# A change to a kernel

A Trainium2 kernel in Tile. Each change is traced through the code before it is run; then its result is given, and at the end why.

## The inputs

From the reference program:

~~~python
D_MODEL = 1024
BATCH = 1
SEQ = 1024
DEPTH = 1
SSD_HEADS = 16
SSD_HEAD_DIM = 64
SSD_WIDTH = SSD_HEADS * SSD_HEAD_DIM
SSD_GROUPS = 2
SSD_STATE = 128
CONV_WIDTH = 4
CHUNK = 128
CONV_CH = SSD_WIDTH + 2 * SSD_GROUPS * SSD_STATE
ATT_HEADS = 16
ATT_HEAD_DIM = 64
ATT_WIDTH = ATT_HEADS * ATT_HEAD_DIM
Q_BLOCK = 128
MIX_WIDTH = SSD_WIDTH + ATT_WIDTH
IN_SIZES = (SSD_WIDTH, CONV_CH, SSD_HEADS, ATT_WIDTH, ATT_WIDTH, ATT_WIDTH, ATT_HEADS)
IN_WIDTH = sum(IN_SIZES)
D_FF = 4 * D_MODEL
EPS = 1e-5
kernel_name = "hymba_ssd_fox_sqrelu_block"
_first_inputs = setup_inputs
_narrow_inputs = setup_inputs
~~~

The reference program's inputs, by name, type and shape:

~~~text
x: float32 [1, 1024, 1024]
norm_mix_w: float32 [1, 1024]
w_in: float32 [1, 1024, 5664]
conv_w: float32 [1, 4, 1536]
conv_b: float32 [1, 1536]
dt_bias: float32 [1, 16]
a_log: float32 [1, 16]
d_skip: float32 [1, 16]
ssd_norm_w: float32 [1, 1024]
f_bias: float32 [1, 16]
w_out: float32 [1, 2048, 1024]
norm_mlp_w: float32 [1, 1024]
w_up: float32 [1, 1024, 4096]
w_down: float32 [1, 4096, 1024]
norm_final_w: float32 [1024]
~~~

## The kernel

This version passes the check below. Parts that the changes do not touch are left out, as marked.

~~~python
from collections import deque
from contextlib import ExitStack
import concourse.bass as bass
import concourse.tile as tile
from concourse import mybir
from concourse._compat import with_exitstack
from concourse.masks import make_identity
F32 = mybir.dt.float32
F32R = mybir.dt.float32r
BF16 = mybir.dt.bfloat16
AF = mybir.ActivationFunctionType
ALU = mybir.AluOpType
AX = mybir.AxisListType
P = 128
T = 1024
D = 1024
NK = D // P
NT = T // P
SSD_W = 1024
NH = 16
HD = 64
GW = 512
GH = 8
COL_Z = 0
COL_X = 1024
COL_B = 2048
COL_C = 2304
COL_DT = 2560
COL_Q = 2576
COL_K = 3600
COL_V = 4624
COL_F = 5648
FF = 4096
NF = FF // P
EPS = 1e-5
NEG = -1e30
FLOOR = -3e38
STAG = 5
VLAG = 4
# ... lines 40 to 59 left out
):
# ... lines 61 to 67 left out
    kept = set()
    class Ordered:
        def __init__(self, engine, key):
            self.engine, self.key = engine, key
        def __getattr__(self, op):
            call = getattr(self.engine, op)
            def run(*args, **kw):
                i = call(*args, **kw)
                if self.key in kept:
                    tc.keep_in_program_order(i)
                return i
            return run
    ve, ac, gp, te, sy = (
        Ordered(e, k)
        for e, k in ((nc.vector, "v"), (nc.scalar, "a"), (nc.gpsimd, "g"), (nc.tensor, "t"), (nc.sync, "s"))
    )
    cp = ctx.enter_context(tc.tile_pool(name="cp", bufs=1))
    mp = ctx.enter_context(tc.tile_pool(name="mp", bufs=1))
    sp = ctx.enter_context(tc.tile_pool(name="sp", bufs=2))
    dp = ctx.enter_context(tc.tile_pool(name="dp", bufs=1, space=bass.MemoryType.DRAM))
    pp = ctx.enter_context(tc.tile_pool(name="pp", bufs=1, space=bass.MemoryType.PSUM))
    BUFS = {"hT": 16, "ws": 2, "w": 6, "q": 12, "v": 4, "p": 4, "p0": 4, "t": 6, "y": 2, "vt": 1}
    PBUFS = {"d": 2, "s": 3, "t": 2, "v": 1}
    def sb(tag, shape, dt, name):
        return mp.tile(shape, dt, name=name, tag=tag, bufs=BUFS[tag])
    def small(shape, tag, name, bufs=4):
        return sp.tile(shape, F32, name=name, tag=tag, bufs=bufs)
    def ps(tag, name):
        return pp.tile([P, 512], F32, name=name, tag=tag, bufs=PBUFS[tag])
    def r32(ap):
        return ap.bitcast(F32)
    xts = []
    def xload(tt):
        xt = sb("q", [P, D], F32, f"x{tt}")
        sy.dma_start(out=xt, in_=xin[tt * P:(tt + 1) * P, :])
        xts.append(xt)
# ... lines 104 to 106 left out
    sy.dma_start(out=mraw, in_=norm_mix_w.rearrange("o (c p) -> (o c) p", p=P))
    ident = cp.tile([P, P], F32, name="ident")
# ... lines 109 to 116 left out
    causal = cp.tile([P, 512], BF16, name="causal")
    ve.memset(causal[:, 0:384], 0.0)
    ve.tensor_copy(causal[:, 384:512], maskf)
    warm = cp.tile([P, 1], F32, name="warm")
    ve.memset(warm, 0.0)
    ac.activation(warm, warm, AF.Exp)
    prm = cp.tile([P, 84], F32, name="prm")
# ... lines 124 to 126 left out
    def conv_wt(j, ct):
        return prm[:, j * 12 + ct:j * 12 + ct + 1]
    def conv_bs(ct):
        return prm[:, 48 + ct:49 + ct]
    def mixw(k):
        return prm[:, 76 + k:77 + k]
    def ssdw(k):
        return prm[:, 60 + k:61 + k]
    def mlpw(k):
        return prm[:, 68 + k:69 + k]
    mhalf = cp.tile([P, 1], F32, name="mhalf")
    ve.memset(mhalf, -0.5)
    def rstd_of(ss, n, name, eps=EPS):
        v = small([P, 1], "rs_v", f"v_{name}")
        gp.tensor_scalar(out=v, in0=ss, scalar1=1.0 / n, scalar2=eps, op0=ALU.mult, op1=ALU.add)
        gp.tensor_tensor(out=v, in0=v, in1=mhalf, op=ALU.pow)
        return v
    def wload(src, name):
        ws = sb("ws", [P, NK, P], F32, f"ws_{name}")
        if not isinstance(src, (list, tuple)):
            src = [(src, 0, P)]
        for s, a, b in src:
            sy.dma_start(out=ws[:, :, a:b], in_=s)
        return ws
    def wsplit(ws, name, th="w", tl="w"):
        wh = sb(th, list(ws.shape), F32R, f"wh_{name}")
        wl = sb(tl, list(ws.shape), F32R, f"wl_{name}")
        m = ws.shape[1] // 2
        for ix in ((slice(None), slice(0, m)), (slice(None), slice(m, 2 * m))):
            gp.tensor_scalar(out=wh[ix], in0=ws[ix], scalar1=1.0, scalar2=1.0, op0=ALU.mult, op1=ALU.mult)
            ve.tensor_tensor(out=wl[ix], in0=ws[ix], in1=r32(wh[ix]), op=ALU.subtract)
        return wh, wl
    def wcols(w, c0, n=P):
        return w[:, c0:c0 + n].rearrange("(k p) c -> p k c", p=P)
# ... lines 161 to 173 left out
    hh = [sb("hT", [P, T], F32R, f"hh{k}") for k in range(NK)]
    hl = [sb("hT", [P, T], F32R, f"hl{k}") for k in range(NK)]
    junk = sb("p", [P, D], F32, "xsq")
    def xscale(tt, by):
        xt = xts[tt]
        ss = small([P, 1], "ss1", f"ss_x{tt}")
        ac.activation(junk, xt, AF.Square, accum_out=ss)
        rs = rstd_of(ss, D, f"x{tt}")
        by.tensor_scalar(out=xt, in0=xt, scalar1=rs, scalar2=1.0, op0=ALU.mult, op1=ALU.mult)
    def xturn(pr, k2):
        pt = ps(("s", "t")[k2 % 2], f"nt_x_{pr}_{k2}")
        for kk in range(2):
# ... lines 186 to 189 left out
        parts = []
# ... lines 191 to 196 left out
        for k, src, dh in parts:
# ... lines 198 to 201 left out
    v_t = sb("p0", [P, NT, 32], F32, "g_v")
    def gates():
        g3 = [P, NT, 32]
        def row(ap):
            return ap.unsqueeze(1).to_broadcast(g3)
        e_t = sb("p0", g3, F32, "g_e")
        ve.scalar_tensor_tensor(out=e_t, in0=v_t, scalar=-1.0, in1=v_t, op0=ALU.mult, op1=ALU.max)
        ac.activation(e_t, e_t, AF.Exp, scale=-1.0)
        s_t = sb("p0", g3, F32, "g_s")
        ve.tensor_scalar_add(s_t, e_t, 2.0)
        ve.reciprocal(s_t, s_t)
        ve.tensor_tensor(out=s_t, in0=s_t, in1=e_t, op=ALU.mult)
        s2_t = sb("p0", g3, F32, "g_s2")
        ve.tensor_tensor(out=s2_t, in0=s_t, in1=s_t, op=ALU.mult)
# ... lines 216 to 221 left out
        ve.scalar_tensor_tensor(out=l_t, in0=l_t, scalar=2.0, in1=s_t, op0=ALU.add, op1=ALU.mult)
        ve.scalar_tensor_tensor(out=s_t, in0=v_t, scalar=0.0, in1=l_t, op0=ALU.max, op1=ALU.add)
# ... lines 224 to 227 left out
        ve.tensor_tensor(out=v_t, in0=s_t, in1=row(hdec), op=ALU.mult)
        sp_t = cp.tile([P, NT, NH], F32, name="g_sp")
# ... lines 230 to 237 left out
    yT_d = dp.tile([2 * SSD_W, T], F32, name="yT_d")
    def mm(out, lhsT, rhs, start=True, stop=True):
        te.matmul(out, lhsT, rhs, start=start, stop=stop)
    def tr(out, in_, idn):
        te.transpose(out, in_, idn)
# ... lines 243 to 248 left out
    def push(prep, body):
        queue.append([list(prep) if prep else [], body])
    def after(n, fn):
        later.append([tick[0] + n, fn])
    def run_later(until):
        due = sorted((x for x in later if x[0] <= until), key=lambda x: x[0])
        later[:] = [x for x in later if x[0] > until]
        for _, fn in due:
            fn()
    def ahead():
        for job in list(queue)[:look[0]]:
            if job[0]:
                job[0].pop(0)()
                return
    def fill(n):
        while n > 0:
            if cur[0] is None:
                if not queue:
                    run_later(1 << 60)
                    return
                job = queue.popleft()
                while job[0]:
                    job[0].pop(0)()
                cur[0] = job[1]()
            try:
                next(cur[0])
                n -= 1
                tick[0] += 1
                run_later(tick[0])
                if tick[0] % every[0] == 0:
                    ahead()
            except StopIteration:
                cur[0] = None
    def drain():
        fill(1 << 30)
    def proj_mm(wh, wl, name, done):
        for th in range(2):
            pd = ps("d", f"pj_{name}_{th}")
            n = 0
            for k in range(NK):
                for a, b in ((wh, hh), (wh, hl), (wl, hh)):
                    mm(pd, a[:, k, :], b[k][:, th * 512:(th + 1) * 512], n == 0, n == 3 * NK - 1)
                    n += 1
                    if n < 3 * NK:
                        yield
            done(th, pd)
            yield
    low = [ve]
    def split_pieces(load, name, w, tag="w", tail=None):
        st = {}
        def first():
            st["s"] = load()
        def half(hf):
            src = st["s"]
            n = src.shape[-1]
# ... lines 304 to 325 left out
    def prep_cols(src, name, w):
        return split_pieces(lambda: wload(src, name), name, w)
    def xbc_job(ct, name, res):
        w = []
        def body():
            raw = sb("p", [P, T], F32, f"raw_{name}")
            def done(th, pd):
                ac.copy(raw[:, th * 512:(th + 1) * 512], pd)
# ... lines 334 to 338 left out
            def tap(s):
                ve.scalar_tensor_tensor(
                    out=acc[:, s:], in0=raw[:, :T - s], scalar=conv_wt(3 - s, ct), in1=acc[:, s:],
                    op0=ALU.mult, op1=ALU.add,
                )
            def last():
                o = sb("q", [P, T], F32, f"xbc_{name}")
                ac.activation(raw, acc, AF.Tanh)
                ve.scalar_tensor_tensor(out=o, in0=raw, scalar=1.0, in1=acc, op0=ALU.add, op1=ALU.mult)
                res[name[:-1] if name[0] != "x" else name[2:]] = o
# ... lines 349 to 379 left out
    def xbc_jobs(g):
        res = {}
        xbc_job(8 + g, f"b{g}", res)
        xbc_job(10 + g, f"c{g}", res)
        xbc_job(4 * g, f"x{g}0", res)
        bc_job(g, res)
        for i in range(1, 4):
            xbc_job(4 * g + i, f"x{g}{i}", res)
        return res
    gw = sb("t", [P, NK, 32], F32, "gw")
    def z_weights(g, cb, nm0, w, gate=False):
# ... lines 391 to 393 left out
        for k0 in range(0, NK, nk):
            m = min(nk, NK - k0)
            nm = f"z{g}_{cb}_{nm0}_{k0}"
            rows = win[k0 * P:(k0 + m) * P]
            def load(rows=rows, nm=nm, m=m):
                ws = sb("p" if gate else "ws", [P, m, 256], F32, f"ws{nm}")
                sy.dma_start(out=ws, in_=wcols(rows, c0, 256))
                return ws
            prep += split_pieces(load, nm, w, "q" if gate and k0 else "w", gw[:, k0:k0 + m, :] if gate else None)
        return prep
    def z_job(g, cb, tts, z, w=None, gate=False):
        prep = None
        nk = 3 if gate else 4
# ... lines 407 to 435 left out
    def hb3(ap):
        return ap.unsqueeze(2).to_broadcast([P, GH, HD])
    def ssd_scan(g, res, z, nfill, pre):
# ... lines 439 to 441 left out
        eb, xd, py_in = {}, {}, {}
        def decay(c, step=0):
            e = sb("p", [P, GH, P], F32, f"eb{g}_{c}")
            sy.dma_start(out=e, in_=cum_d[h0:h0 + GH, c * P:(c + 1) * P].partition_broadcast(P))
            eb[c] = e
            def heads(i0, i1):
                for h in range(i0, i1):
                    cs = tq["cum"][:, c, h0 + h:h0 + h + 1]
                    ac.activation(e[:, h, :], e[:, h, :], AF.Relu, scale=-1.0, bias=cs)
            def expo():
                ac.activation(e, e, AF.Exp, scale=-1.0)
            def times():
                ve.tensor_tensor(
                    out=e, in0=e, in1=cbm[:, c, :].unsqueeze(1).to_broadcast([P, GH, P]), op=ALU.mult
                )
# ... lines 457 to 478 left out
        def put(c):
            yf = py_in.pop(c)
            py = ps("v", f"py{g}_{c}")
            for i in range(4):
                tr(py[:, i * P:(i + 1) * P], yf[:, i * P:(i + 1) * P], ident)
            yt = sb("p0", [P, 4, P], F32, f"yt{g}_{c}")
            ac.copy(yt.rearrange("p i t -> p (i t)"), py)
            sy.dma_start(
                out=yT_d[g * GW:(g + 1) * GW, c * P:(c + 1) * P].rearrange("(i p) t -> p i t", p=P), in_=yt
            )
# ... lines 489 to 519 left out
                t2 = sb("p0", [P, GH, HD], F32, f"yo{nm}")
# ... lines 521 to 531 left out
            yf = sb("p0", [P, GW], F32, f"y{nm}")
# ... lines 533 to 545 left out
    def qk_job(h):
# ... lines 547 to 561 left out
                def dup(o, i):
                    gp.tensor_scalar(
                        out=o, in0=r32(i), scalar1=1.0, scalar2=1.0, op0=ALU.mult, op1=ALU.mult
                    )
                def kpart():
                    ac.copy(k1[64:128, s], pd[64:128])
                    ve.tensor_tensor(
                        out=k2[0:64, s], in0=pd[64:128], in1=r32(k1[64:128, s]), op=ALU.subtract
                    )
# ... lines 571 to 581 left out
        )
    def v_job(pr):
        w = []
        def body():
            v2 = [sb("v", [P, NT, P], F32R, f"v{pr}_{a}") for a in range(2)]
            vts = []
            def done(hf, pd):
                vt = sb("vt", [P, 512], F32, f"vt{pr}_{hf}")
                ac.copy(vt, pd)
                vts.append(vt)
# ... lines 592 to 596 left out
                def split(a):
                    src = p3[:, :, a * HD:(a + 1) * HD]
                    dh = v2[a][:, hf * 4:hf * 4 + 4, 0:HD]
                    dl = v2[a][:, hf * 4:hf * 4 + 4, HD:P]
                    ac.copy(dh, src)
                    ve.tensor_tensor(out=dl, in0=src, in1=r32(dh), op=ALU.subtract)
# ... lines 603 to 617 left out
        nm = f"{h}_{i}"
# ... lines 619 to 626 left out
        last = b == nb - 1
# ... lines 628 to 665 left out
    def tp_step(h, g, j):
        i0 = max(0, j - 4 * g)
        w0 = i0 * P
        tp = ps("t", f"tp{h}_{g}_{j}")
        for ii in range(i0, 4):
            tr(tp[:, ii * P:(ii + 1) * P], scores[h, 4 * g + ii][:, j * P:(j + 1) * P], ident)
        ph = sb("t", [P, 512], F32R, f"ph{h}_{g}_{j}")
        pl = sb("t", [P, 512], F32R, f"pl{h}_{g}_{j}")
        ac.copy(ph[:, w0:], tp[:, w0:])
        ve.tensor_tensor(out=pl[:, w0:], in0=tp[:, w0:], in1=r32(ph[:, w0:]), op=ALU.subtract)
        turned[h, g, j] = ph, pl, w0
# ... lines 677 to 693 left out
    def s_cost(h, i, b):
        w = min((i + 1) * P - b * 512, 512)
        return 2 * max(w, 256)
    EG = 4
    h1 = {}
    def oproj_jobs(eg, row=None):
        w = []
        prep = []
        for e in range(EG):
            ee = eg * EG + e
            def load(ee=ee):
                ws = sb("ws", [P, D], F32, f"wso{ee}")
                sy.dma_start(out=ws, in_=wout[ee * P:(ee + 1) * P, :])
                return ws
# ... lines 708 to 710 left out
        def yload(th, e):
            ee = eg * EG + e
            yr[th, e] = sb("ws", [P, 512], F32, f"yr{ee}_{th}")
            sy.dma_start(out=yr[th, e], in_=yT_d[ee * P:(ee + 1) * P, th * 512:(th + 1) * 512])
# ... lines 715 to 737 left out
        def ytag(th, e):
            if eg == 0:
                return "hT"
            if eg < EG - 1 or th == 0:
                return "vp"[th]
            return "t" if e < 3 else "y"
# ... lines 744 to 786 left out
    sy.dma_start(out=gw[:, :, 0:16], in_=wcols(win, COL_DT, 16))
    sy.dma_start(out=gw[:, :, 16:32], in_=wcols(win, COL_F, 16))
    xload(4)
    xload(5)
    dskip = cp.tile([P, NH], F32, name="dskip")
    sy.dma_start(out=dskip, in_=d_skip[0].partition_broadcast(P))
    hbias = cp.tile([P, 32], F32, name="hbias")
    sy.dma_start(out=hbias[:, 0:16], in_=dt_bias[0].partition_broadcast(P))
    sy.dma_start(out=hbias[:, 16:32], in_=f_bias[0].partition_broadcast(P))
    xload(6)
    xload(7)
    hsgn = cp.tile([P, 32], F32, name="hsgn")
    ve.memset(hsgn[:, 0:16], 1.0)
    ve.memset(hsgn[:, 16:32], -1.0)
    hdec = cp.tile([P, 32], F32, name="hdec")
    ve.memset(hdec[:, 16:32], -1.0)
    sy.dma_start(out=hdec[:, 0:16], in_=a_log[0].partition_broadcast(P))
    praw = sb("t", [76, P], F32, "praw")
    sy.dma_start(out=praw[0:48], in_=conv_w.rearrange("o j (c p) -> (o j c) p", p=P))
    sy.dma_start(out=praw[48:60], in_=conv_b.rearrange("o (c p) -> (o c) p", p=P))
    sy.dma_start(out=praw[60:68], in_=ssd_norm_w.rearrange("o (c p) -> (o c) p", p=P))
    sy.dma_start(out=praw[68:76], in_=norm_mlp_w.rearrange("o (c p) -> (o c) p", p=P))
# ... lines 809 to 823 left out
    for pr in range(4):
# ... lines 825 to 860 left out
    cum_d = dp.tile([16, T], F32, name="cum_d")
    sy.dma_start(out=cum_d, in_=cum_t[0:16])
    cq_d = dp.tile([16, 4, T], F32, name="cq_d")
    ck_d = dp.tile([16, 4, T], F32, name="ck_d")
# ... lines 865 to 867 left out
    ve.tensor_tensor(out=c2, in0=c_t, in1=r32(c1), op=ALU.subtract)
    onr = sb("q", [32, T], F32R, "g_onr")
    ve.tensor_scalar(out=onr, in0=c_t, scalar1=0.0, scalar2=1.0, op0=ALU.mult, op1=ALU.add)
    sy.dma_start(out=cq_d[:, 0, :], in_=r32(c1[16:32]))
    sy.dma_start(out=cq_d[:, 1, :], in_=r32(onr[16:32]))
    sy.dma_start(out=cq_d[:, 2, :], in_=r32(c2[16:32]))
    sy.dma_start(out=cq_d[:, 3, :], in_=r32(onr[16:32]))
# ... lines 875 to 878 left out
    sy.dma_start(out=ck_d[:, 0, :], in_=r32(onr[16:32]))
    sy.dma_start(out=ck_d[:, 1, :], in_=r32(n1[16:32]))
    sy.dma_start(out=ck_d[:, 2, :], in_=r32(onr[16:32]))
    sy.dma_start(out=ck_d[:, 3, :], in_=r32(n2[16:32]))
    ce_d = dp.tile([16, NT], F32, name="ce_d")
# ... lines 884 to 886 left out
    cdb = cp.tile([P, NH, NT], F32, name="cdb")
# ... lines 888 to 895 left out
    for nm in ("cum", "ecum", "dec"):
        tq[nm] = cp.tile([P, NT, NH], F32, name=f"tq_{nm}")
# ... lines 898 to 946 left out
    def width(h, g, j):
        return 512 - P * max(0, j - 4 * g)
    own = {}
    for n, st in enumerate(steps):
# ... lines 951 to 955 left out
        own[st] = c
    target = sum(own[st] for st in steps if st[0] == 3) / 12 + 3072
    debt = 0.0
    tp_step(*steps[0])
    for n, st in enumerate(steps):
        h, g, j = st
        if g == 0 and j == 0:
            if h + 2 < NH:
# ... lines 964 to 969 left out
        if n + 1 < len(steps):
            tp_step(*steps[n + 1])
        debt += max(0.0, target - own[st])
        units = plan.get(st, ())
        total = int(debt / 512)
        debt -= 512 * total
        seq = [("s", u) for u in units]
        if j == 4 * g + 3:
            seq = [("v", st)] + seq + [None]
        else:
            seq = seq + [("v", st)]
        parts = len(seq)
        for k, unit in enumerate(seq):
            fill(total * (k + 1) // parts - total * k // parts)
            if unit is not None:
                (s_bank if unit[0] == "s" else pv_step)(*unit[1])
    kept.discard("t")
    drain()
    for eg in range(1, EG - 1):
        oproj_jobs(eg)
    h1_d = dp.tile([T, D], F32, name="h1_d")
    HK = NK // 2
    gq = {m: [None] * HK for m in ("b11", "b21", "b22", "t1", "t2", "t3", "t4")}
    nts, sq_ss = {}, {}
    def gtile(m, k):
        o = sb("hT" if m in ("b11", "b21", "t1", "t2") else "q", [P, 2, 512], F32R, f"g_{m}_{k}")
        gq[m][k] = o
        return o
    def parts(o, src, low_by):
        ac.copy(o[:, 0], src)
        low_by.tensor_tensor(out=o[:, 1], in0=src, in1=r32(o[:, 0]), op=ALU.subtract)
    def norm_row(tt, dh):
        if tt < NT - 1 and dh == 0:
            return
        if tt not in nts:
            nts[tt] = sb("ws" if tt in (4, 5) else "p", [P, D], F32, f"hn{tt}")
            sq_ss[tt] = small([P, 2], "ss3", f"ss_m{tt}", 8)
        nt, ss = nts[tt], sq_ss[tt]
        if tt == NT - 1:
            sl = slice(dh * 512, (dh + 1) * 512)
            ac.activation(nt[:, sl], h1[tt][:, sl], AF.Square, accum_out=ss[:, dh:dh + 1])
            if dh == 0:
                return
            gp.tensor_tensor(out=ss[:, 0:1], in0=ss[:, 0:1], in1=ss[:, 1:2], op=ALU.add)
        else:
            ac.activation(nt, h1[tt], AF.Square, accum_out=ss[:, 0:1])
        rs = rstd_of(ss[:, 0:1], D, f"m{tt}")
        ve.tensor_scalar_mul(nt, h1[tt], rs)
        sy.dma_start(out=h1_d[tt * P:(tt + 1) * P, :], in_=h1[tt])
    def quarter(m, k, pt, w):
        o = gtile(m, k)
        ac.activation(o[:, 0, :], pt, AF.Copy, scale=w)
        ve.scalar_tensor_tensor(
            out=o[:, 1, :], in0=pt, scalar=w, in1=r32(o[:, 0, :]), op0=ALU.mult, op1=ALU.subtract
        )
    cc, ta = {}, {}
    def left(j):
        k, i = j // 2, j % 2
        kk = k + HK * i
        if i == 0:
            cc[k] = sb("q", [P, 2, 512], F32, f"cc{k}")
        pt = ps("ttv"[j % 3], f"nt_l{kk}")
        for ti in range(4):
            tr(pt[:, ti * P:(ti + 1) * P], nts[ti][:, kk * P:(kk + 1) * P], ident)
        quarter(("b11", "b21")[i], k, pt, mlpw(kk))
        ac.activation(cc[k][:, i, :], pt, AF.Copy, scale=mlpw(kk))
    p12, p22 = {}, {}
    def right_turn(k, hf):
        if k % 2 == 0:
            p12[k // 2, hf] = ps("t", f"nt_r{k}_{hf}")
        if hf == 0:
            p22[k] = ps("sssv"[k], f"nt_r{k + HK}")
        for ti in range(2):
            c0 = (k % 2) * 256 + ti * P
            tr(p12[k // 2, hf][:, c0:c0 + P], nts[4 + 2 * hf + ti][:, k * P:(k + 1) * P], ident)
        for ti in range(2):
            c0 = hf * 256 + ti * P
            kk = k + HK
            tr(p22[k][:, c0:c0 + P], nts[4 + 2 * hf + ti][:, kk * P:(kk + 1) * P], ident)
    def right_sums(k, hf):
        sl = slice(hf * 256, (hf + 1) * 256)
        src = p12[k // 2, hf][:, (k % 2) * 256:(k % 2) * 256 + 256]
        if hf == 0:
            ta[k] = sb("q", [P, 2, 512], F32, f"ta{k}")
        ve.scalar_tensor_tensor(
            out=ta[k][:, 0, sl], in0=src, scalar=mlpw(k), in1=cc[k][:, 0, sl], op0=ALU.mult, op1=ALU.subtract
        )
        ac.activation(cc[k][:, 0, sl], src, AF.Copy, scale=mlpw(k))
        ve.scalar_tensor_tensor(
            out=ta[k][:, 1, sl], in0=p22[k][:, sl], scalar=mlpw(k + HK), in1=ta[k][:, 0, sl],
            op0=ALU.mult, op1=ALU.subtract,
        )
    NPAIR = NF // 2
    U = [P, 2, HK, P]
    uraw, uop = {}, {}
    def up_load(p):
        uraw[p] = []
        for hf in range(2):
            ws = sb("v", [P, HK, 2 * P], F32, f"ws_up{p}_{hf}")
            sy.dma_start(out=ws, in_=wcols(wup[hf * 512:(hf + 1) * 512], p * 2 * P, 2 * P))
            uraw[p].append(ws)
    def up_split(p, m, thrift=False):
        k1, k2 = uraw[p]
        a11, a21, a12, a22 = k1[:, :, 0:P], k1[:, :, P:], k2[:, :, 0:P], k2[:, :, P:]
        ops = uop.setdefault(p, {"a11": a11, "a12": a12, "a22": a22})
        def add(m, x, y, op, by, into=None):
            ops[m] = sb("p0", [P, HK, P], F32, f"us_{m}_{p}") if into is None else into
            by.tensor_tensor(out=ops[m], in0=x, in1=y, op=op)
        if m == "s1" and (thrift or "s1" not in ops):
            add("s1", a21, a22, ALU.add, gp)
        elif m == "s2":
            add("s1", a21, a22, ALU.add, gp)
            add("s2", ops["s1"], a11, ALU.subtract, gp, ops["s1"] if thrift else None)
        elif m == "s3":
            add("s3", a11, a21, ALU.subtract, gp)
        elif m == "s4":
            add("s4", a12, ops["s2"], ALU.subtract, gp if thrift else ve, ops["s2"] if thrift else None)
        o = sb("w", U, F32R, f"uo_{m}_{p}")
        parts(o, ops[m], ve)
        ops[m + "o"] = o
    def up_mm(bank, p, m, b, first):
        o = uop[p][m + "o"]
        n = 0
        for k in range(HK):
            g = gq[b][k]
            for x, y in ((0, 0), (0, 1), (1, 0)):
                n += 1
                te.matmul(
                    bank, o[:, x, k, :], g[:, y, :], start=first and n == 1, stop=n == 3 * HK,
                    skip_group_check=True,
                )
    uc_d = [dp.tile([P, 4, 7, P], F32, name=f"uc_d{p}") for p in range(NPAIR)]
    UM = ("a11", "s1", "s3", "s2", "a12", "s4", "a22")
    def v3(ap):
        return ap.rearrange("p (i t) -> p i t", t=P)
    class Up:
        def __init__(self, p, tags="dst"):
            self.p, self.tags = p, tags
            self.bank, self.st = {}, {}
            self.u3 = None
        def prod(self, c, m, b):
            first = c not in self.bank
            if first:
                self.bank[c] = ps(self.tags["abc".index(c)], f"pu_{c}{self.p}")
            up_mm(self.bank[c], self.p, m, b, first)
            return self.bank[c]
        def view(self, m):
            n = UM.index(m)
            j = n // 2
            if j not in self.st:
                self.st[j] = sb(("p", "p", "ws")[(3 * self.p + j) % 3], [P, 4, 2, P], F32, f"uc{self.p}_{j}")
            return self.st[j][:, :, n % 2, :]
        def tmp(self, nm):
            return sb("t", [P, 512], F32, f"u{nm}_{self.p}")
        def p1(self):
            a = self.prod("a", "a11", "b11")
            self.t1 = sb(("y", "y", "vt")[self.p % 3], [P, 512], F32, f"ut1_{self.p}")
            ac.copy(self.t1, a)
        def p2(self):
            a = self.prod("a", "a12", "b21")
            v = self.view("a11")
            ac.activation(v, v3(a), AF.Relu)
            ac.activation(v, v, AF.Square)
        def p6(self):
            b = self.prod("b", "s2", "t2")
            self.u2 = self.tmp("u2")
            ve.tensor_tensor(out=self.u2, in0=b, in1=self.t1, op=ALU.add)
        def third(self, bank):
            if self.u3 is None:
                self.u3 = self.tmp("u3")
                ve.tensor_tensor(out=self.u3, in0=bank, in1=self.half, op=ALU.add)
            else:
                ve.tensor_tensor(out=self.u3, in0=bank, in1=self.u3, op=ALU.add)
                ac.activation(self.u3, self.u3, AF.Relu)
                ac.activation(self.u3, self.u3, AF.Square)
        def p7(self):
            self.half = self.t1
            self.third(self.prod("b", "s3", "t3"))
        def p5(self):
            self.half = self.t1
            self.third(self.prod("c", "s1", "t1"))
        def p4(self):
            b = self.prod("b", "a22", "t4")
            v = self.view("a12")
            ve.tensor_tensor(out=v, in0=v3(b), in1=v3(self.t1), op=ALU.add)
            ac.activation(v, v, AF.Relu)
            ac.activation(v, v, AF.Square)
        def p3(self):
            c = self.prod("c", "s4", "b22")
            u2 = self.u2
            ve.tensor_tensor(out=u2, in0=c, in1=u2, op=ALU.add)
            ac.activation(u2, u2, AF.Relu)
            ac.activation(u2, u2, AF.Square)
            a21, a22, view = v3(u2), v3(self.u3), self.view
            gp.tensor_tensor(out=view("s3"), in0=view("a11"), in1=a21, op=ALU.subtract)
            gp.tensor_tensor(out=view("s1"), in0=a21, in1=a22, op=ALU.add)
            gp.tensor_tensor(out=view("s2"), in0=view("s1"), in1=view("a11"), op=ALU.subtract)
            gp.tensor_tensor(out=view("s4"), in0=view("a12"), in1=view("s2"), op=ALU.subtract)
            d = uc_d[self.p]
            for j in range(3):
                sy.dma_start(out=d[:, :, 2 * j:2 * j + 2, :], in_=self.st[j])
            sy.dma_start(out=d[:, :, 6, :], in_=a22)
    OP = {"p1": "a11", "p2": "a12", "p6": "s2", "p7": "s3", "p5": "s1", "p4": "a22", "p3": "s4"}
    ups = {}
    def row(tt, dh):
        norm_row(tt, dh)
        if dh == 1 and tt == 3:
            for p in range(2):
                up_load(p)
            for j in range(2 * HK):
                after(24 + 5 * j, lambda j=j: left(j))
            for n, (p, m) in enumerate(((0, "a11"), (1, "a11"), (0, "a12"), (1, "a12"), (0, "s2"), (1, "s2"))):
                after(34 + 9 * n, lambda p=p, m=m: up_split(p, m, True))
            for k in range(HK):
                after(72 + 5 * k, lambda k=k: (right_turn(k, 0), right_sums(k, 0)))
    oproj_jobs(EG - 1, row)
    fill(2 * (EG - 2) * NT * 3 * EG + NT * 3 * EG)
    kept.add("t")
    drain()
    for p in range(2):
        ups[p] = Up(p, "dts")
    ups[0].p1()
    ups[1].p1()
    for k in range(HK):
        right_turn(k, 1)
    for k in range(HK):
        right_sums(k, 1)
        parts(gtile("t2", k), ta[k][:, 1, :], ve)
    ups[0].p2()
    ups[1].p2()
    ups[0].p6()
    ups[1].p6()
    tb = {}
    for k in range(HK):
        tb[k] = sb("t", [P, 512], F32, f"tb{k}_3")
        ve.scalar_tensor_tensor(
            out=tb[k], in0=p22[k], scalar=mlpw(k + HK), in1=cc[k][:, 0, :], op0=ALU.mult, op1=ALU.subtract
        )
        parts(gtile("t3", k), tb[k], ve)
        if k < 2:
            up_split(k, "s3", True)
    for k in range(HK):
        parts(gtile("t1", k), ta[k][:, 0, :], ve)
        tb[k] = sb("t", [P, 512], F32, f"tb{k}_4")
        gp.tensor_tensor(out=tb[k], in0=cc[k][:, 1, :], in1=ta[k][:, 1, :], op=ALU.subtract)
    ups[0].p7()
    ups[1].p7()
    for k in range(HK):
        quarter("b22", k, p22[k], mlpw(k + HK))
    for p in range(2):
        up_split(p, "s1", True)
    ups[0].p5()
    ups[1].p5()
    for k in range(HK):
        parts(gtile("t4", k), tb[k], gp)
    for m, pr in (("a22", "p4"), ("s4", "p3")):
        for p in range(2):
            up_split(p, m, True)
        for p in range(2):
            getattr(ups[p], pr)()
    kept.discard("t")
    for p in range(2, NPAIR - 2):
        up_load(p)
        u = Up(p)
        for m in ("p1", "p6", "p2", "p7", "p5", "p4", "p3"):
            up_split(p, OP[m])
            getattr(u, m)()
    tails = [Up(p) for p in (NPAIR - 2, NPAIR - 1)]
    for u in tails:
        up_load(u.p)
    for m in ("p1", "p2", "p6", "p5", "p7", "p4", "p3"):
        for u in tails:
            up_split(u.p, OP[m], True)
        for u in tails:
            getattr(u, m)()
    CP = 2
    NCH = NPAIR // CP
    draw, dop, us_in = {}, {}, {}
    acc = {}
    wring = ["hT"] * 14 + ["w"] * 6 + ["hT"] * 2
    uring = ["q"] * 4 + ["p"] * 4 + ["ws"] * 2
    nd, nu = [0], [0]
    def down_load(p):
        draw[p] = []
        for f in range(2):
            ws = sb("v", [P, D], F32, f"wsd{p}_{f}")
            sy.dma_start(out=ws, in_=wdown[(2 * p + f) * P:(2 * p + f + 1) * P, :])
            draw[p].append(ws)
    def down_split(p):
        f1, f2 = draw[p]
        b11, b12, b21, b22 = f1[:, 0:512], f1[:, 512:], f2[:, 0:512], f2[:, 512:]
        src = {"b11": b11, "b21": b21, "b22": b22}
        def add(m, x, y, op):
            src[m] = sb("t", [P, 512], F32, f"ds_{m}_{p}")
            gp.tensor_tensor(out=src[m], in0=x, in1=y, op=op)
        def out(m):
            o = sb(wring[nd[0] % len(wring)], [P, 2, 512], F32R, f"do_{m}_{p}")
            nd[0] += 1
            if p < CP:
                parts(o, src[m], ve)
            else:
                hb = ps("s", f"hb_{m}_{p}")
                ac.copy(hb.bitcast(F32R), src[m])
                ac.copy(o[:, 0], src[m])
                ve.tensor_tensor(out=o[:, 1], in0=src[m], in1=hb, op=ALU.subtract)
            dop[p, m] = o
        out("b11")
        add("t1", b12, b11, ALU.subtract)
        out("t1")
        add("t3", b22, b12, ALU.subtract)
        out("t3")
        add("t2", b22, src["t1"], ALU.subtract)
        out("t2")
        out("b21")
        out("b22")
        add("t4", b21, src["t2"], ALU.subtract)
        out("t4")
    def down_in(c, i):
        for a, b in ((0, 4), (4, 7)):
            for p in range(c * CP, (c + 1) * CP):
                o = sb(uring[nu[0] % len(uring)], [P, 2, b - a, P], F32R, f"ui{p}_{i}_{a}")
                nu[0] += 1
                sy.dma_start(out=r32(o[:, 1]), in_=uc_d[p][:, i, a:b])
                ac.copy(o[:, 0], r32(o[:, 1]))
                gp.tensor_tensor(out=o[:, 1], in0=r32(o[:, 1]), in1=r32(o[:, 0]), op=ALU.subtract)
                us_in[p, i, a // 4] = o
    def down_mm(c, i):
        last = c == NCH - 1
        def prod(bank, m, b, first):
            j = UM.index(m)
            n, total = 0, 3 * CP
            for p in range(c * CP, (c + 1) * CP):
                w = dop[p, b]
                u = us_in[p, i, j // 4]
                for x, y in ((0, 0), (0, 1), (1, 0)):
                    n += 1
                    te.matmul(
                        bank, u[:, x, j % 4, :], w[:, y, :], start=first and n == 1,
                        stop=n == total, skip_group_check=True,
                    )
        def read(bank, dst):
            ve.tensor_tensor(out=dst, in0=dst, in1=bank, op=ALU.add)
        h11, h12 = h1[i][:, 0:512], h1[i][:, 512:]
        h21, h22 = h1[i + 4][:, 0:512], h1[i + 4][:, 512:]
        nm = f"{c}_{i}"
        ba = ps("d", f"pn_a{nm}")
        prod(ba, "a11", "b11", True)
        read(ba, h11)
        bb = ps("t", f"pn_b{nm}")
        prod(bb, "s1", "t1", True)
        read(bb, h22)
        bc = ps("d", f"pn_c{nm}")
        prod(bc, "s3", "t3", True)
        read(bc, h22)
        prod(ba, "s2", "t2", False)
        if c == 0:
            acc[i] = sb("p0", [P, 512], F32, f"acc{i}")
            ac.copy(acc[i], ba)
        else:
            read(ba, acc[i])
        if last:
            for dst in (h22, h12, h21):
                gp.tensor_tensor(out=dst, in0=dst, in1=acc[i], op=ALU.add)
        bd = ps("v", f"pn_d{nm}")
        prod(bd, "a12", "b21", True)
        read(bd, h11)
        prod(bb, "s4", "b22", False)
        read(bb, h12)
        if last:
            final(i)
        prod(bc, "a22", "t4", False)
        read(bc, h21)
        if last:
            final(i + 4)
    def final(tt):
        sq = sb("hT", [P, D], F32, f"fsq{tt}")
        ss = small([P, 2], "ss2", f"ss_f{tt}")
        for hf in (1, 0) if tt >= 4 else (0, 1):
            sl = slice(hf * 512, (hf + 1) * 512)
            ac.activation(sq[:, sl], h1[tt][:, sl], AF.Square, accum_out=ss[:, hf:hf + 1])
        gp.tensor_tensor(out=ss[:, 0:1], in0=ss[:, 0:1], in1=ss[:, 1:2], op=ALU.add)
        rs = rstd_of(ss[:, 0:1], D, f"f{tt}")
        for hf in range(2):
            sl = slice(hf * 512, (hf + 1) * 512)
            if hf == 0 or tt == NT - 1:
                ve.scalar_tensor_tensor(
                    out=sq[:, sl], in0=h1[tt][:, sl], scalar=rs, in1=wfb[:, sl], op0=ALU.mult, op1=ALU.mult
                )
            else:
                ac.activation(sq[:, sl], h1[tt][:, sl], AF.Copy, scale=rs)
                gp.tensor_tensor(out=sq[:, sl], in0=sq[:, sl], in1=wfb[:, sl], op=ALU.mult)
            (sy, ac)[hf if tt == NT - 1 else 0].dma_start(out=yout[tt * P:(tt + 1) * P, sl], in_=sq[:, sl])
    for p in range(CP):
        down_load(p)
        down_split(p)
    h1 = {}
    for i in range(4):
        if i < 2:
            down_in(0, i)
        for tt in (i, i + 4):
            h1[tt] = sb("q", [P, D], F32, f"h1b_{tt}")
            sy.dma_start(out=h1[tt], in_=h1_d[tt * P:(tt + 1) * P, :])
    wfb = None
    slots = [(c, i) for c in range(NCH) for i in range(4)]
    for n, (c, i) in enumerate(slots):
        if c + 1 < NCH and i % 2 == 0:
            down_load((c + 1) * CP + i // 2)
        if wfb is None and c == NCH - 1:
            wfb = sb("v", [P, D], F32, "wfb")
            sy.dma_start(out=wfb, in_=norm_final_w.partition_broadcast(P))
        down_mm(c, i)
        if n + 2 < len(slots):
            down_in(*slots[n + 2])
        if c + 1 < NCH and i % 2 == 1:
            down_split((c + 1) * CP + i // 2)
_INS = [
    "x", "norm_mix_w", "w_in", "conv_w", "conv_b", "dt_bias", "a_log", "d_skip", "ssd_norm_w",
    "f_bias", "w_out", "norm_mlp_w", "w_up", "w_down", "norm_final_w",
]
_OUTS = [((1, 1024, 1024), "float32")]
def kernel(**inputs):
# ... lines 1391 to 1397 left out
    for name in _INS:
        a = _np.ascontiguousarray(inputs[name])
        arrays[f"in_{name}_dram"] = a
        args.append(
            nc.dram_tensor(f"in_{name}_dram", a.shape, _mybir.dt.from_np(a.dtype), kind="ExternalInput").ap()
        )
    for i, (shape, dtype) in enumerate(_OUTS):
        dt = _mybir.dt.from_np(_np.dtype(dtype))
        args.append(nc.dram_tensor(f"out_{i}_dram", shape, dt, kind="ExternalOutput").ap())
# ... lines 1407 to 1412 left out
~~~

## The check

Each version is built for the chip and then run in the instruction-level simulator with its race detector on. The run must end, and the outputs must be finite and agree with the reference within bounds. A version can fail by a data race, a semaphore race, a deadlock, NaN or inf, wrong values, a read of memory that it has not written, or a refusal by the build. The simulator fills memory that was never written with NaN and refuses most reads of bytes that still belong to an earlier tile. Tile gives a tile its slot at its first write; tiles of one tag take their slots in the order in which the code first writes them, while other ready work may be reordered; a deadlock over slots is found when the kernel is built. The race detector takes semaphore waits and drains, with what follows from them, as order. Queue order serves between TensorE's matmuls and transposes, except in the row-tile case below; on another engine it does not order a compute instruction's write after an earlier compute instruction's read, whatever the distance. It also counts as data races, when nothing orders them, two engines on one PSUM bank and 32-partition quadrant, reads included; two matmuls from different row tiles of one tiling mode into one bank and quadrant; and two Pool instructions in which different Q7 cores both read or both write the same 16 partitions, the cores being counted from each operand's start partition. A wait on an engine's compute instruction covers its earlier compute instructions. Most reads of SBUF or PSUM bytes last written under another tensor's name are refused, padding included.

## Change 1, to the kernel above

~~~diff
--- before.py
+++ after.py
@@ -1121,59 +1121,72 @@
             return self.st[j][:, :, n % 2, :]
         def tmp(self, nm):
             return sb("t", [P, 512], F32, f"u{nm}_{self.p}")
-        def p1(self):
-            a = self.prod("a", "a11", "b11")
+        def m1(self):
+            self.prod("a", "a11", "b11")
+        def r1(self):
             self.t1 = sb(("y", "y", "vt")[self.p % 3], [P, 512], F32, f"ut1_{self.p}")
-            ac.copy(self.t1, a)
-        def p2(self):
-            a = self.prod("a", "a12", "b21")
+            ac.copy(self.t1, self.bank["a"])
+        def m2(self):
+            self.prod("a", "a12", "b21")
+        def r2(self):
             v = self.view("a11")
-            ac.activation(v, v3(a), AF.Relu)
+            ac.activation(v, v3(self.bank["a"]), AF.Relu)
             ac.activation(v, v, AF.Square)
-        def p6(self):
-            b = self.prod("b", "s2", "t2")
+        def m6(self):
+            self.prod("b", "s2", "t2")
+        def r6(self):
             self.u2 = self.tmp("u2")
-            ve.tensor_tensor(out=self.u2, in0=b, in1=self.t1, op=ALU.add)
+            ve.tensor_tensor(out=self.u2, in0=self.bank["b"], in1=self.t1, op=ALU.add)
         def third(self, bank):
             if self.u3 is None:
                 self.u3 = self.tmp("u3")
-                ve.tensor_tensor(out=self.u3, in0=bank, in1=self.half, op=ALU.add)
+                ve.tensor_tensor(out=self.u3, in0=bank, in1=self.t1, op=ALU.add)
             else:
                 ve.tensor_tensor(out=self.u3, in0=bank, in1=self.u3, op=ALU.add)
                 ac.activation(self.u3, self.u3, AF.Relu)
                 ac.activation(self.u3, self.u3, AF.Square)
-        def p7(self):
-            self.half = self.t1
-            self.third(self.prod("b", "s3", "t3"))
-        def p5(self):
-            self.half = self.t1
-            self.third(self.prod("c", "s1", "t1"))
-        def p4(self):
-            b = self.prod("b", "a22", "t4")
+        def m7(self):
+            self.prod("b", "s3", "t3")
+        def r7(self):
+            self.third(self.bank["b"])
+        def m5(self):
+            self.prod("c", "s1", "t1")
+        def r5(self):
+            self.third(self.bank["c"])
+        def m4(self):
+            self.prod("b", "a22", "t4")
+        def r4(self):
             v = self.view("a12")
-            ve.tensor_tensor(out=v, in0=v3(b), in1=v3(self.t1), op=ALU.add)
+            ve.tensor_tensor(out=v, in0=v3(self.bank["b"]), in1=v3(self.t1), op=ALU.add)
             ac.activation(v, v, AF.Relu)
             ac.activation(v, v, AF.Square)
-        def p3(self):
-            c = self.prod("c", "s4", "b22")
+        def m3(self):
+            self.prod("c", "s4", "b22")
+        def r3(self):
             u2 = self.u2
-            ve.tensor_tensor(out=u2, in0=c, in1=u2, op=ALU.add)
+            ve.tensor_tensor(out=u2, in0=self.bank["c"], in1=u2, op=ALU.add)
             ac.activation(u2, u2, AF.Relu)
             ac.activation(u2, u2, AF.Square)
-            a21, a22, view = v3(u2), v3(self.u3), self.view
+        def sums(self, by=None):
+            a21, a22, view = v3(self.u2), v3(self.u3), self.view
             gp.tensor_tensor(out=view("s3"), in0=view("a11"), in1=a21, op=ALU.subtract)
             gp.tensor_tensor(out=view("s1"), in0=a21, in1=a22, op=ALU.add)
             gp.tensor_tensor(out=view("s2"), in0=view("s1"), in1=view("a11"), op=ALU.subtract)
             gp.tensor_tensor(out=view("s4"), in0=view("a12"), in1=view("s2"), op=ALU.subtract)
             d = uc_d[self.p]
             for j in range(3):
-                sy.dma_start(out=d[:, :, 2 * j:2 * j + 2, :], in_=self.st[j])
-            sy.dma_start(out=d[:, :, 6, :], in_=a22)
-    OP = {"p1": "a11", "p2": "a12", "p6": "s2", "p7": "s3", "p5": "s1", "p4": "a22", "p3": "s4"}
-    ups = {}
+                (by or sy).dma_start(out=d[:, :, 2 * j:2 * j + 2, :], in_=self.st[j])
+            (by or sy).dma_start(out=d[:, :, 6, :], in_=a22)
+        def step(self, n):
+            getattr(self, f"m{n}")()
+            getattr(self, f"r{n}")()
+            if n == 3:
+                self.sums()
+    OP = {1: "a11", 2: "a12", 6: "s2", 7: "s3", 5: "s1", 4: "a22", 3: "s4"}
     def row(tt, dh):
         norm_row(tt, dh)
         if dh == 1 and tt == 3:
+            kept.add("g")
             for p in range(2):
                 up_load(p)
             for j in range(2 * HK):
@@ -1181,73 +1194,111 @@
             for n, (p, m) in enumerate(((0, "a11"), (1, "a11"), (0, "a12"), (1, "a12"), (0, "s2"), (1, "s2"))):
                 after(34 + 9 * n, lambda p=p, m=m: up_split(p, m, True))
             for k in range(HK):
-                after(72 + 5 * k, lambda k=k: (right_turn(k, 0), right_sums(k, 0)))
+                after(74 + 5 * k, lambda k=k: (right_turn(k, 0), right_sums(k, 0)))
     oproj_jobs(EG - 1, row)
     fill(2 * (EG - 2) * NT * 3 * EG + NT * 3 * EG)
     kept.add("t")
     drain()
-    for p in range(2):
-        ups[p] = Up(p, "dts")
-    ups[0].p1()
-    ups[1].p1()
-    for k in range(HK):
-        right_turn(k, 1)
-    for k in range(HK):
-        right_sums(k, 1)
-        parts(gtile("t2", k), ta[k][:, 1, :], ve)
-    ups[0].p2()
-    ups[1].p2()
-    ups[0].p6()
-    ups[1].p6()
+    kept.update("tvag")
+    u0, u1 = pair = [Up(p, "dts") for p in range(2)]
     tb = {}
-    for k in range(HK):
+    def hi(m, k, src):
+        ac.copy(gtile(m, k)[:, 0], src)
+    def lo(m, k, src):
+        o = gq[m][k]
+        ve.tensor_tensor(out=o[:, 1], in0=src, in1=r32(o[:, 0]), op=ALU.subtract)
+    def third_sum(k):
         tb[k] = sb("t", [P, 512], F32, f"tb{k}_3")
         ve.scalar_tensor_tensor(
             out=tb[k], in0=p22[k], scalar=mlpw(k + HK), in1=cc[k][:, 0, :], op0=ALU.mult, op1=ALU.subtract
         )
         parts(gtile("t3", k), tb[k], ve)
-        if k < 2:
-            up_split(k, "s3", True)
-    for k in range(HK):
-        parts(gtile("t1", k), ta[k][:, 0, :], ve)
+    def fourth_sum(k):
         tb[k] = sb("t", [P, 512], F32, f"tb{k}_4")
         gp.tensor_tensor(out=tb[k], in0=cc[k][:, 1, :], in1=ta[k][:, 1, :], op=ALU.subtract)
-    ups[0].p7()
-    ups[1].p7()
+        o = gtile("t4", k)
+        gp.tensor_scalar(out=o[:, 0], in0=tb[k], scalar1=1.0, scalar2=1.0, op0=ALU.mult, op1=ALU.mult)
+        gp.tensor_tensor(out=o[:, 1], in0=tb[k], in1=r32(o[:, 0]), op=ALU.subtract)
+    u0.m1()
+    u0.r1()
+    u1.m1()
+    up_split(0, "s3", True)
+    u1.r1()
     for k in range(HK):
-        quarter("b22", k, p22[k], mlpw(k + HK))
-    for p in range(2):
-        up_split(p, "s1", True)
-    ups[0].p5()
-    ups[1].p5()
+        right_turn(k, 1)
+    up_split(1, "s3", True)
+    u0.m2()
+    u1.m2()
     for k in range(HK):
-        parts(gtile("t4", k), tb[k], gp)
-    for m, pr in (("a22", "p4"), ("s4", "p3")):
-        for p in range(2):
-            up_split(p, m, True)
-        for p in range(2):
-            getattr(ups[p], pr)()
-    kept.discard("t")
+        right_sums(k, 1)
+        parts(gtile("t2", k), ta[k][:, 1, :], ve)
+    u0.r2()
+    u0.m6()
+    u1.m6()
+    third_sum(0)
+    third_sum(1)
+    u1.r2()
+    u0.r6()
+    third_sum(2)
+    third_sum(3)
+    u1.r6()
+    u0.m7()
+    u1.m7()
+    for k in range(HK):
+        fourth_sum(k)
+    quarter("b22", 0, p22[0], mlpw(HK))
+    quarter("b22", 1, p22[1], mlpw(HK + 1))
+    parts(gtile("t1", 0), ta[0][:, 0, :], ve)
+    up_split(0, "s1", True)
+    for k in range(1, HK):
+        parts(gtile("t1", k), ta[k][:, 0, :], ve)
+    up_split(1, "s1", True)
+    u0.m5()
+    u1.m5()
+    u0.r7()
+    u1.r7()
+    up_split(0, "a22", True)
+    u0.r5()
+    up_split(1, "a22", True)
+    u1.r5()
+    quarter("b22", 2, p22[2], mlpw(HK + 2))
+    quarter("b22", 3, p22[3], mlpw(HK + 3))
+    u0.m4()
+    u1.m4()
+    up_split(0, "s4", True)
+    u0.r4()
+    up_split(1, "s4", True)
+    u1.r4()
+    u0.m3()
+    u1.m3()
+    kept.clear()
+    kept.add("t")
+    u0.r3()
+    u1.r3()
+    u0.sums()
+    u1.sums()
+    kept.clear()
     for p in range(2, NPAIR - 2):
         up_load(p)
         u = Up(p)
-        for m in ("p1", "p6", "p2", "p7", "p5", "p4", "p3"):
-            up_split(p, OP[m])
-            getattr(u, m)()
+        for n in (1, 6, 2, 7, 5, 4, 3):
+            up_split(p, OP[n])
+            u.step(n)
     tails = [Up(p) for p in (NPAIR - 2, NPAIR - 1)]
     for u in tails:
         up_load(u.p)
-    for m in ("p1", "p2", "p6", "p5", "p7", "p4", "p3"):
+    for n in (1, 2, 6, 5, 7, 4, 3):
         for u in tails:
-            up_split(u.p, OP[m], True)
+            up_split(u.p, OP[n], True)
         for u in tails:
-            getattr(u, m)()
+            getattr(u, f"m{n}")()
+            getattr(u, f"r{n}")()
     CP = 2
     NCH = NPAIR // CP
     draw, dop, us_in = {}, {}, {}
     acc = {}
-    wring = ["hT"] * 14 + ["w"] * 6 + ["hT"] * 2
-    uring = ["q"] * 4 + ["p"] * 4 + ["ws"] * 2
+    wring = ["hT"] * 14 + ["w"] * 6 + ["ws"] * 2
+    uring = ["q"] * 8 + ["p"] * 2
     nd, nu = [0], [0]
     def down_load(p):
         draw[p] = []
@@ -1265,13 +1316,10 @@
         def out(m):
             o = sb(wring[nd[0] % len(wring)], [P, 2, 512], F32R, f"do_{m}_{p}")
             nd[0] += 1
-            if p < CP:
-                parts(o, src[m], ve)
-            else:
-                hb = ps("s", f"hb_{m}_{p}")
-                ac.copy(hb.bitcast(F32R), src[m])
-                ac.copy(o[:, 0], src[m])
-                ve.tensor_tensor(out=o[:, 1], in0=src[m], in1=hb, op=ALU.subtract)
+            hb = ps("v" if p < CP else "s", f"hb_{m}_{p}")
+            ac.copy(hb.bitcast(F32R), src[m])
+            ac.copy(o[:, 0], src[m])
+            ve.tensor_tensor(out=o[:, 1], in0=src[m], in1=hb, op=ALU.subtract)
             dop[p, m] = o
         out("b11")
         add("t1", b12, b11, ALU.subtract)
@@ -1315,7 +1363,7 @@
         ba = ps("d", f"pn_a{nm}")
         prod(ba, "a11", "b11", True)
         read(ba, h11)
-        bb = ps("t", f"pn_b{nm}")
+        bb = ps("t" if c or i else "s", f"pn_b{nm}")
         prod(bb, "s1", "t1", True)
         read(bb, h22)
         bc = ps("d", f"pn_c{nm}")
@@ -1325,11 +1373,14 @@
         if c == 0:
             acc[i] = sb("p0", [P, 512], F32, f"acc{i}")
             ac.copy(acc[i], ba)
-        else:
+        elif not last:
             read(ba, acc[i])
+        if c == NCH - 2:
+            for dst in (h22, h12, h21):
+                gp.tensor_tensor(out=dst, in0=dst, in1=acc[i], op=ALU.add)
         if last:
             for dst in (h22, h12, h21):
-                gp.tensor_tensor(out=dst, in0=dst, in1=acc[i], op=ALU.add)
+                read(ba, dst)
         bd = ps("v", f"pn_d{nm}")
         prod(bd, "a12", "b21", True)
         read(bd, h11)
@@ -1366,8 +1417,11 @@
     for i in range(4):
         if i < 2:
             down_in(0, i)
+        if i == 2:
+            for u in tails:
+                u.sums()
         for tt in (i, i + 4):
-            h1[tt] = sb("q", [P, D], F32, f"h1b_{tt}")
+            h1[tt] = sb(("hT", "q", "q", "p")[i], [P, D], F32, f"h1b_{tt}")
             sy.dma_start(out=h1[tt], in_=h1_d[tt * P:(tt + 1) * P, :])
     wfb = None
     slots = [(c, i) for c in range(NCH) for i in range(4)]
~~~

### Trace

1. The diff, in order.
 - `p1`..`p7` of `Up` become `m*` (matmuls), `r*` (PSUM reads) and `sums` (gpsimd sums and stores). Banks are d/t/s; SBUF tags are y/vt/t/p/ws.
 - `row`: `kept.add("g")`, and the `right_turn`/`right_sums` offset goes 72 to 74.
 - Start of the up product: `kept.update("tvag")`, then a new interleaving. It touches `t2`, `t1` (tag hT), `t3`, `t4`, `b22`, `cc`, `ta` (tag q), `tb` (tag t) and `p22` (banks s, v).
 - The middle loop uses `step`; the tails run `m`/`r` without `sums`.
 - `wring` ends in two ws instead of hT; `uring` becomes eight q and two p.
 - `down_split`: the first two pairs also go through an `hb` bank, tag v.
 - `down_mm`: the first `bb` moves to tag s; the last chunk reads `ba` straight into three halves; the `acc` add moves to chunk 6.
 - Reload: the tails' `sums` run at i = 2; `h1b` moves to tags hT, q, q, p.

2. The `Up` split. `m1` writes bank a, and `r1` reads `self.bank["a"]`, set by the first `prod`. `third` uses `self.t1` directly, as `half` was always `t1`. `sums` reads `u2` and `u3`, written by `r6`/`r3` and by both `third` calls. `m2` accumulates onto a without a start after `r1` has read it: both `r1` calls precede `m2` in code. `m6` opens b, `m7` adds after `r6`, and `m4` adds after `r7`. These closures hold on dependencies traced by tile.

3. Does the new order fit tag q? `BUFS` gives `"q": 12`. `gtile` puts `b11`, `b21`, `t1`, `t2` in hT and everything else, so `t3`, `t4`, `b22`, in q. `cc[k] = sb("q", ...)` and `ta[k] = sb("q", ...)` add four each.
 - After `right_sums(k, 0)` and `left`: 4 cc + 4 ta = 8 live.
 - `third_sum(0..3)` writes `t3` 0..3: 12 live. No cc is free yet, because `fourth_sum` still reads `cc[k][:, 1, :]`. It fits exactly.
 - `fourth_sum(0)`: gpsimd writes `tb[0]` from `cc[0]` and `ta[0]`. That is the last reader of `cc[0]`; its slot goes to `t4` 0. The same holds for k = 1, 2 and 3. After the loop: 4 ta + 4 t3 + 4 t4 = 12 live.

4. Next line: `quarter("b22", 0, p22[0], mlpw(HK))`. Its first instruction is `ac.activation(o[:, 0, :], pt, AF.Copy, scale=w)` into a new q tile, the thirteenth. Can any of the twelve be released by then?
 - `t3` is read by `m7` of every later `Up`, up to pair 15, and `t4` by every `m4`. Neither is released before pair 15's `m7` and `m4`, and those later products need `b22` from `m3`.
 - `ta[0]`: its readers are `right_sums`, `parts(gtile("t2", 0), ta[0][:, 1, :], ve)`, `fourth_sum(0)`, and `parts(gtile("t1", 0), ta[0][:, 0, :], ve)`. The last stands two lines below, after both quarters.
 - `ta[1..3]`: their last reads, in `parts(gtile("t1", k), ...)`, come later still, after `up_split(0, "s1", True)`.
 So `b22` 0 needs a `ta` slot, and the first release of one comes after `t1` 0.

5. Could the scheduler lift the `t1` read above the quarter? `parts` begins `ac.copy(o[:, 0], src)`, on ScalarE, the engine of the quarter's activation. `kept.update("tvag")` put "a" into `kept`, and no line removes it until `kept.clear()` after `u1.m3()`. `Ordered` therefore passes both instructions to `tc.keep_in_program_order`. The activation stands first on ScalarE waiting for a slot; the copy that would release `ta[0]` stands behind it. ScalarE's queue is strict FIFO by the Trainium skill's page on TensorE, so no overtaking happens there either.

6. Could `b22` 0 take a `cc` slot ahead of some `t4`? Tiles of one tag are first written in code order, so all four `t4` come first. Even setting that aside, four cc slots would have to serve three `t4` and two `b22` before `t1` 0 is copied. On gpsimd each `fourth_sum(k)` writes `t4` k before the read that frees `cc[k+1]`, also kept in order. Five demands on four slots leave the cycle in place.

7. The old order as a check on the count: 4 cc + 4 ta + 4 t3 = 12; then `t1` parts and all `tb` of fourth kind, which release cc and ta; then four `b22` and four `t4`, taking eight released slots. That balanced at 12. The new order asks for the quarter before the `t1` parts, which is exactly where the surplus arises. Left-out lines cannot add q slots; `BUFS` and `sb` are printed.

8. PSUM for the same stretch: `u0.m5` and `u1.m5` need two s banks. `p22` 0..2 hold all three, and quarters 0 and 1 release two of them. That dependency is met in code order, but it lies beyond the blocked quarter.

9. Tail `sums` at i = 2. Tag p: `uc14_0`, `uc15_0`, then `uc14_1`, `uc15_1` make four; `h1b_3` and `h1b_7` take the slots freed by the stores. Tag ws: `uc14_2`, `uc15_2` live until the stores; the first fourteen `do` tiles are all hT, so nothing in between asks for ws. The first two `down_in` calls make eight q tiles and need only pairs 0 and 1. This closes.

10. `wring`: 14 hT, 6 w, 2 ws. Chunk 0 holds 14 hT, and `h1b_0`, `h1b_4` bring hT to 16. Chunk 1 takes 6 w, 2 ws and 6 hT, the hT ones asked for after `down_mm(0, 3)`. At most 14 + 7 = 21 of 22 ring places are live. In q, eight `uring` tiles plus four `h1b` give 12. In the last chunk six hT are held and eight `fsq` remain. It balances.

11. Last chunk: `ba` is read three times into h22, h12 and h21, while `acc` through chunk 6 is added on gpsimd at c = 6. `acc` gets c = 0 by copy, 1..6 by `read`, and chunk 7 directly: each sum counted once. `hb` in bank v is written by ScalarE as a 4-byte dtype and read by VectorE with one PSUM input. Legal.

12. Weighing: the slot cycle of steps 3 to 6 does not depend on timing, and it is reached when slots are assigned at build, before any value is computed. The forecast is a deadlock over tag q, between the `b22` 0 activation and the `t1` 0 copy behind it on ScalarE.

Verdict before the run: it deadlocks (chance of passing: 4 in 100).

### Result

The version deadlocked.

~~~text
DeadlockException: Deadlock detected!
Tile g_b22_0_10773 (needed by I-10774, InstActivation from kernel.py::75) is waiting for a slot of tag 'q' of pool 'mp' (bufs=12); all of that tag's slots are held by g_t3_0_10704, g_t3_1_10709, g_t3_2_10719, g_t3_3_10724, g_t4_0_10755, g_t4_1_10760, g_t4_2_10765, g_t4_3_10770, ta0_10493, ta1_10513, ta2_10528, ta3_10547.
Tile ws_up3_0_11085 (needed by I-11086, InstDMACopy from kernel.py::75) is waiting for a slot of tag 'v' of pool 'mp' (bufs=4); all of that tag's slots are held by ws_up0_1_10253, ws_up1_1_10257, ws_up2_0_10937, ws_up2_1_10939.
Tile us_s1_2_10959 (needed by I-10960, InstTensorTensor from kernel.py::75) is waiting for a slot of tag 'p0' of pool 'mp' (bufs=4); all of that tag's slots are held by us_s1_0_10467, us_s1_0_10782, us_s1_1_10502, us_s1_1_10796.
If the tiles on a line above must be live at the same time, raise bufs= for their tag or give some of them another tag.
  line 1461, in kernel: with _tile.TileContext(nc) as tc:
~~~

## Trying a fix

Steps 4 and 5 found it: `g_b22_0_10773` is the thirteenth tile for `bufs=12` of tag 'q'; the listed `ta0_10493` is freed only by the later `t1` 0 reads. Quarters 0 and 1 must follow the `t1` parts yet precede `u0.m5()`, which needs their PSUM banks.

~~~diff
--- before.py
+++ after.py
@@ -1247,10 +1247,10 @@
     for k in range(HK):
         fourth_sum(k)
-    quarter("b22", 0, p22[0], mlpw(HK))
-    quarter("b22", 1, p22[1], mlpw(HK + 1))
     parts(gtile("t1", 0), ta[0][:, 0, :], ve)
     up_split(0, "s1", True)
     for k in range(1, HK):
         parts(gtile("t1", k), ta[k][:, 0, :], ve)
+    quarter("b22", 0, p22[0], mlpw(HK))
+    quarter("b22", 1, p22[1], mlpw(HK + 1))
     up_split(1, "s1", True)
     u0.m5()
~~~

All four `ta` slots are now released before `b22` 0 asks for one, so tag q ends at four `t3`, four `t4` and four `b22`. Two s banks still come free before both `m5`. The `v` and `p0` lines of the message wait behind the same block. The remaining risk is a hidden fault in the deferred `sums`, where tag t keeps four tiles and leaves two for `down_split`; in code order two are enough. Chance of passing: 85 in 100.

The patched version passed the check.

The patched version passed, so the new place of the quarters cures the slot cycle and no second fault shows; it was not run on a chip. "Quarters 0 and 1 must follow the `t1` parts" is too wide: quarter 0 needs only `t1` 0 before it, and quarter 1 only `t1` 0 and 1. Nor must the quarters precede `u0.m5()`: that matmul can wait for its bank on TensorE while they run on ScalarE and VectorE. The limit is on VectorE, where `u0.r5()` waits for `u0.m5()` and so must stand behind quarter 0, and `u1.r5()` behind quarter 1. The patch gives up `quarter("b22", ...)` ahead of `t1` and adds a little order behind `t1` 2 and 3; the rest of the change stays.

## Why change 1 failed

The deciding rule, that a tile waits until a slot of its tag is free, is in the message; that one tag's tiles are first written in code order is in the check's text. The kernel before the change was protected by its code order: all `t1` parts stood before the `b22` loop. Its printed lines also put only `"t"`, TensorE's key, into `kept`.

On a chip. The build stops while the instructions are being ordered, so no program exists and nothing reaches a chip.

The trace in hindsight. Steps 3 to 5 decided it and hold: the count of tag `q`, the release that comes too late, and the kept order on ScalarE. The message settles step 6's doubt, since the `cc` slots did go to `t4`. The patched version moves only the two quarters, and its pass bears out what steps 8 to 11 found on PSUM banks, the late `sums`, `wring`, `uring` and the last chunk. The trace did not follow the `v` and `p0` waits, which the message adds and which were gone after the patch. Step 5 reads the effect of `tc.keep_in_program_order` from its name, as its body is not printed. The message fits an order kept on each engine by itself: `us_s1_0_10782` and `us_s1_1_10796`, written by `gp` after the quarters in code, hold slots while the quarter waits.

To carry over. When a change reorders tile writes on an engine kept in program order, count the tag's live tiles at each first write; a tile whose slot must come from a reader placed later on that same engine, or from one that itself waits for that write, can never be written.
